# A change to a kernel

A Trainium2 kernel in raw Bass. Each change is traced through the code before it is run; then its result is given, and at the end why.

## The inputs

From the reference program:

~~~python
D_MODEL = 2048
BATCH = 1
SEQ = 256
DEPTH = 1
DEC_BATCH = 8
DEC_SEQ = 8
PAST_LEN = 2048
PAGE_SIZE = 128
MIX_WIDTH = D_MODEL // 2
RWKV_HEAD_DIM = 64
RWKV_HEADS = MIX_WIDTH // RWKV_HEAD_DIM
DECAY_RANK = 64
AAA_RANK = 64
GATE_RANK = 128
SGU_CHUNK = 128
SGU_GROUPS = 8
SGU_GROUP_DIM = MIX_WIDTH // SGU_GROUPS
XATTN_HEADS = 4
XATTN_HEAD_DIM = MIX_WIDTH // XATTN_HEADS
MEM_LEN = 256
N_BRANCH = 3
D_FF = 11 * D_MODEL // 4
CONV_WIDTH = 3
RMS_EPS = 1e-6
LN_EPS = 1e-5
GN_EPS = 64e-5
N_SHIFT = 3 * MIX_WIDTH + DECAY_RANK + AAA_RANK + GATE_RANK
N_IN = N_SHIFT + 2 * MIX_WIDTH + MIX_WIDTH + N_BRANCH * D_MODEL
kernel_name = 'rwkv7_sgu_memxattn_gated_hybrid_step'
_drawn_inputs = setup_inputs
def setup_inputs(seed: int = 0) -> dict:
    key = jax.random.key(seed)
    ks = iter(jax.random.split(key, 48))
    f32 = jnp.float32
    L, D, W, F2 = DEPTH, D_MODEL, MIX_WIDTH, 2 * D_FF
    nrm = lambda shape, s: jax.random.normal(next(ks), shape, f32) * s
    gain = lambda shape: 1.0 + nrm(shape, 0.05)
    return {
        'x_prompt': nrm((BATCH, SEQ, D), 1.0),
        'x_sample': nrm((DEC_BATCH, DEC_SEQ, D), 1.0),
        'mem_prompt': nrm((BATCH, MEM_LEN, D), 1.0),
        'state_wkv': nrm((L, DEC_BATCH, RWKV_HEADS, RWKV_HEAD_DIM, RWKV_HEAD_DIM), 0.3),
        'state_shift': nrm((L, DEC_BATCH, N_SHIFT), 1.0),
        'cache_mem_k': nrm((L, DEC_BATCH, MEM_LEN, XATTN_HEADS, XATTN_HEAD_DIM), 1.0),
        'cache_mem_v': nrm((L, DEC_BATCH, MEM_LEN, XATTN_HEADS, XATTN_HEAD_DIM), 1.0),
        'state_ffn_conv': nrm((L, DEC_BATCH, CONV_WIDTH - 1, F2), 1.0),
        'g_pre_mix': gain((L, D)),
        'w_in': nrm((L, D, N_IN), D ** -0.5),
        'mu_shift': jax.random.uniform(next(ks), (L, N_SHIFT), f32),
        'w0': jax.random.uniform(next(ks), (L, W), f32, -5.0, -0.5),
        'w_decay': nrm((L, DECAY_RANK, W), DECAY_RANK ** -0.5),
        'a0': nrm((L, W), 0.5),
        'w_aaa': nrm((L, AAA_RANK, W), AAA_RANK ** -0.5),
        'w_gate': nrm((L, GATE_RANK, W), GATE_RANK ** -0.5),
        'k_k': 0.85 + nrm((L, W), 0.05),
        'k_a': gain((L, W)),
        'r_k': nrm((L, RWKV_HEADS, RWKV_HEAD_DIM), 0.1),
        'lnx_w': gain((L, W)),
        'lnx_b': nrm((L, W), 0.02),
        'sgu_g': gain((L, W)),
        'sgu_b': nrm((L, W), 0.02),
        'w_s': nrm((L, SGU_GROUPS, SGU_CHUNK, SGU_CHUNK), SGU_CHUNK ** -0.5),
        'b_s': 1.0 + nrm((L, SGU_GROUPS, SGU_CHUNK), 0.1),
        'g_mem': gain((L, D)),
        'w_mem_k': nrm((L, D, W), D ** -0.5),
        'w_mem_v': nrm((L, D, W), D ** -0.5),
        'w_branch': nrm((L, N_BRANCH, W, D), W ** -0.5),
        'w_out': nrm((L, D, D), D ** -0.5),
        'g_post_mix': gain((L, D)),
        'g_pre_ffn': gain((L, D)),
        'w_up': nrm((L, D, F2), D ** -0.5),
        'conv_w': nrm((L, CONV_WIDTH, F2), CONV_WIDTH ** -0.5),
        'conv_b': nrm((L, F2), 0.02),
        'w_down': nrm((L, D_FF, D), D_FF ** -0.5),
        'g_post_ffn': gain((L, D)),
    }
def setup_inputs(seed=0):
    import zlib
    import numpy as np
    out = dict(_drawn_inputs(seed))
    spreads = {}
    factors = {'lnx_b': 6.371, 'sgu_b': 2.835, 'conv_b': 3.433}
    for name, (base, spread) in spreads.items():
        noise = np.random.default_rng([zlib.crc32(name.encode()), seed]).standard_normal(out[name].shape)
        drawn = base * np.exp(spread * noise) if base else spread * noise
        out[name] = __import__('jax').numpy.asarray(drawn.astype(out[name].dtype))
    for name, factor in factors.items():
        out[name] = (out[name] * factor).astype(out[name].dtype)
    return out
~~~

## The kernel

This version passes the check below. Parts that the changes do not touch are left out, as marked.

~~~python
from contextlib import ExitStack, contextmanager
import concourse.bass as bass
from concourse import mybir
F32 = mybir.dt.float32
F32R = mybir.dt.float32r
ALU = mybir.AluOpType
ACT = mybir.ActivationFunctionType
AX_X = mybir.AxisListType.X
ds = bass.ds
P = 128
D = 2048
KD = D // P
# ... lines 13 to 52 left out
class Prog:
# ... lines 54 to 65 left out
    def loop(self, start, end, per):
        with self.eng.Fori(start, end) as i:
# ... lines 68 to 71 left out
            before = dict(self.n)
            yield i
            got = {m: self.n[m] - before.get(m, 0) for m in self.n if self.n[m] != before.get(m, 0)}
# ... lines 75 to 78 left out
def hybrid_step(nc, A, O):
    ctx = ExitStack()
    with ctx:
# ... lines 82 to 353 left out
                        else:
                            pe.wait_ge(S("tok_normed"), 5)
                        x_transposes(pe, x_tok, k, bank[4 + k % 4]).then_inc(S("entry_ps"), 1)
                pe.wait_ge(S("lo_done"), u + 1)
                for tt in range(2):
                    t = 2 * g + tt
                    if u % 4 == 0:
                        bank_free(pe, t)
                    for k in range(4):
                        kk, r = 4 * (u % 4) + k, slice(128 * tt, 128 * tt + 128)
                        a_h, a_l = ah[:, kk, r], al_[:, kk, r]
                        w_h, w_l = hi[s][:, 512 * k:512 * k + 512], lo[s][:, 512 * k:512 * k + 512]
                        last = three(pe, bank[t % 4][:, :], a_h, a_l, w_h, w_l, kk == 0, kk == KD - 1)
                    last.then_inc(S("parts"), 1)
        def mem_act(act, aa):
            for u in range(16):
                hi_unit(act, u + 2)
                if 1 <= u <= 3:
                    j, m = u + 1, TS if u == 3 else P
                    act.wait_ge(S("x_in"), 48)
                    act.wait_ge(S("mem_lo"), 8)
                    aa.do(act.activation(mixf[0:m, 0:D], x_tok[u - 1], ACT.Square, accum_out=ss[0:m, j:j + 1]),
                          "sum_x" if u == 3 else None)
                if u % 4 == 3:
                    for t in range(2 * (u // 4), 2 * (u // 4) + 2):
                        tile_ready(act, u, part=t % 2 + 1)
                        if t == 0:
                            act.wait_ge(S("mem_lo"), 8)
                        if t >= 4:
                            act.wait_ge(S(f"mem_stored{t % 4}"), 16)
                        act.activation(mkv_stage[t % 4], bank[t % 4][:, :], ACT.Copy).then_inc(S(f"tile_out{t % 4}"), 1)
                if u == 3:
                    act.wait_ge(S("ms_ready"), 2)
                    aa.do(act.activation(rs[:, 2:5], ss[:, 2:5], ACT.Sqrt), "rms_ready")
        def mem_dve(dve, vv):
            def norm_x(j):
                m = TS if j == 2 else P
                vv.do(dve.tensor_scalar(x_tok[j], x_tok[j], rs[0:m, 2 + j:3 + j], None, ALU.mult), "tok_normed")
            for u in range(16):
                lo_unit(dve, u + 2)
                if u == 3:
                    dve.wait_ge(S("sum_x"), 1)
                    vv.do(dve.tensor_scalar(ss[:, 2:5], ss[:, 2:5], 1.0 / D, RMS_EPS, ALU.mult, ALU.add), "ms_ready")
                elif u == 4:
                    dve.wait_ge(S("rms_ready"), 2)
                    vv.do(dve.reciprocal(rs[:, 2:5], rs[:, 2:5]))
                    norm_x(0)
                elif u == 5:
                    norm_x(1)
                    norm_x(2)
                elif 7 <= u < 15:
                    for k in (2 * (u - 7), 2 * (u - 7) + 1):
                        dve.wait_ge(S("entry_ps"), 11 + k)
                        vv.do(dve.tensor_scalar(mix[:, k, :], bank[4 + k % 4][:, 0:T], pcol("g_pre_mix", k), None, ALU.mult), "x_g")
        def mem_pool(pool):
            for t in range(8):
                pool.wait_ge(S(f"tile_out{t % 4}"), t // 4 + 1)
                g, tt = t // 2, t % 2
                dst = O["mem_k"] if g < 2 else O["mem_v"]
                pool.dma_start(dst[128 * tt:128 * tt + 128, 512 * (g % 2):512 * (g % 2) + 512], mkv_stage[t % 4])\
                    .then_inc(S(f"mem_stored{t % 4}"), 16)
        def split_x_act(act, aa):
            act.wait_ge(S("x_g"), KD)
            tile_ready(act, 15)
            for c in range(4):
                aa.do(act.activation(ah[:, 4 * c:4 * c + 4, :], mix[:, 4 * c:4 * c + 4, :], ACT.Copy), "xn_hi")
            for t in range(4):
                act.wait_ge(S(f"mem_stored{t}"), 32)
        def split_x_dve(dve, vv):
            tile_ready(dve, 15)
            for c in range(4):
                dve.wait_ge(S("xn_hi"), c + 1)
                vv.do(dve.tensor_tensor(al_[:, 4 * c:4 * c + 4, :], mix[:, 4 * c:4 * c + 4, :], ah[:, 4 * c:4 * c + 4, :],
                                        ALU.subtract), "xn_lo")
            for t in range(4):
                dve.wait_ge(S(f"mem_stored{t}"), 32)
        ATT_B = [(f"sc{b}", f"ka{b}", f"pt{b}", f"kb{b}", f"oo{b}", f"ot{b}") for b in range(NB)]
        ATT_P = [(f"ps{n}", f"pp{n}", f"po{n}") for n in range(8)]
        UNITS_W, U_W, T_W = 34, U_GUQ + 16, T_GUQ + 16
        RW_ORDER = (12, 0, 4, 8, 1, 2, 3, 5, 6, 7, 9, 10, 11)
# ... lines 434 to 442 stand in the diff
        ORDER_RW.append("ps0")
        for n in range(8):
            ORDER_RW += ([f"ps{n + 1}"] if n < 7 else []) + [f"pp{n}", f"po{n}"]
        ORDER_RW += ["wz", "wq"]
        AT_STEP, _n = {}, 0
        for name in ORDER_RW:
            _n += STEPS_RW.get(name, 0)
            AT_STEP[name] = _n
        ALL_W = 8 * UNITS_W
        assert AT_STEP["kt0"] >= 66 and _n <= ALL_W, (AT_STEP, ALL_W)
        class Beside:
            def __init__(self, lag, unit, group):
                self.n, self.lag, self.unit, self.group = 0, lag, unit, group
            def due(self, step):
                while self.n < UNITS_W and 8 * (self.n + 1) + self.lag <= step:
                    self.unit(self.n)
                    if self.n % 2:
                        self.group(self.n // 2)
                    self.n += 1
            def before(self, name):
                self.due(AT_STEP[name])
        def beside_act(act):
            def unit(n):
                hi_unit(act, U_W + n + 2)
            def group(g):
                for c in range(2):
                    b = (T_W + 2 * g + c) % 4
                    tile_ready(act, U_W + 2 * g + 1, part=c + 1)
                    if g < 4:
                        act.activation(q[:, 2 * g + c, 0:T], bank[b][:, 0:T], ACT.Copy).then_inc(S(f"tile_out{b}"), 1)
                        continue
                    k = 2 * RW_ORDER[g - 4] + c
                    s8 = rw[:, k, TP:T].rearrange("p (b t) -> p b t", b=NB)
                    p8 = bank[b][:, TP:T].rearrange("p (b t) -> p b t", b=NB)
                    act.activation(rw[:, k, 0:TP], bank[b][:, 0:TP], ACT.Copy, scale=keep_mu[:, k:k + 1])
                    act.activation(s8[:, :, 1:TB], p8[:, :, 1:TB], ACT.Copy, scale=keep_mu[:, k:k + 1])
                    act.activation(last_t.rearrange("p (s k) -> p s k", s=NB + 1)[:, :, k],
                                   bank[b][:, TP - 1:T].rearrange("p (s t) -> p s t", t=1)[:, 0:65:8, 0], ACT.Copy)\
                       .then_inc(S("rw_part"), 1)
            return Beside(1, unit, group)
        def beside_dve(dve):
            def unit(n):
                lo_unit(dve, U_W + n + 2)
            def group(g):
                for c in range(2) if g >= 4 else ():
                    k, b = 2 * RW_ORDER[g - 4] + c, (T_W + 2 * g + c) % 4
                    mu = pcol("mu_shift", k)
                    dve.wait_ge(S("rw_part"), 2 * (g - 4) + c + 1)
                    dve.scalar_tensor_tensor(out=rw[:, k, 1:TP], in0=bank[b][:, 0:TP - 1], scalar=mu, in1=rw[:, k, 1:TP],
                                             op0=ALU.mult, op1=ALU.add)
                    s8 = rw[:, k, TP:T].rearrange("p (b t) -> p b t", b=NB)
                    p8 = bank[b][:, TP:T].rearrange("p (b t) -> p b t", b=NB)
                    dve.scalar_tensor_tensor(out=s8[:, :, 1:TB], in0=p8[:, :, 0:TB - 1], scalar=mu, in1=s8[:, :, 1:TB],
                                             op0=ALU.mult, op1=ALU.add)
                    dve.scalar_tensor_tensor(out=s8[:, :, 0], in0=p8[:, :, 0], scalar=keep_mu[:, k:k + 1], in1=s8[:, :, 0],
                                             op0=ALU.mult, op1=ALU.add).then_inc(S(f"tile_out{b}"), 1)
            return Beside(2, unit, group)
        wa_in, sg = qr[:, 0:T], qr[:, T:2 * T]
        s0t = qr[:, 896:1408].rearrange("p (b v) -> p b v", b=NB)
        alm = qr[:, 1408:1920].rearrange("p (b t) -> p b t", b=NB)
        st_pp = [qr[:, 1920:1984], qr[:, 1984:2048]]
        xs_, sa_ = qr[:, 2048:2112], qr[:, 2112:2176]
        be_t, ka_t, v_, alp, be, ka, rh, t_r, t_ad, t_bd, t_bo, t_rt, t_bk, t_cb, t_ck, bon = [wslot(n) for n in range(16)]
        v_t, t_a2, t_b2 = v_, be, ka
        sam = wk[:, 8 * T:8 * T + 512].rearrange("p (b v) -> p b v", b=NB)
        vtm = wk[:, 8 * T + 512:8 * T + 1024].rearrange("p (b v) -> p b v", b=NB)
        y_, ym, ysq = t_r, t_cb, t_ck
        cum, ldx, pt, tmp = be, ka, t_bk, t_bd
        rk = t_bo
        kkv, av = rw[:, 24, 0:T], rw[:, 25, 0:T]
        sq = qr[:, 2316:2636]
        wlr = qr[:, 640:896]
        pend_p, pend_s = qr[:, 2176:2180], qr[:, 2180:2188]
        sp_out = qr[0:64, 2188:2316]
        s_out = zz[0:64, 640:1664]
        s0raw = zz[64:128, 640:1664]
        RING = (4, 5, 7)
        PR = {}
        for _n in ["s0t", "bonus", "A", "B", "Bk", "Cb", "Ck", "beT", "kaT", "vT", "A2", "B2",
                   "R1", "RT1", "A4", "B4", "R2", "RT2", "Q", "QT", "Q2", "QT2", "QT4", "W1", "W2", "W3", "z", "za",
# ... lines 523 to 611 left out
        def wkv_start_dve(dve, vv, beside):
# ... lines 613 to 621 left out
            beside.before("wq")
# ... lines 623 to 764 left out
        def prepare_act(act, aa, j, ps=None, beside=None):
            if beside:
                beside.before("wq")
# ... lines 768 to 817 left out
        def wkv_start_pe(pe, steps):
# ... lines 819 to 821 left out
            products(STEPS_RW["wz"])
# ... lines 823 to 827 left out
            products(STEPS_RW["wq"])
# ... lines 829 to 832 left out
        def wkv_pe(pe, n):
            u, t = U_BR[n], T_BR[n]
            with pe.Fori(4 * n, 4 * n + 4) as i:
# ... lines 836 to 850 left out
                def begin(name, *needs):
# ... lines 852 to 858 left out
                    if p >= 3 and name != "g":
                        before = list(PR)[p - 3]
                        if before in OUT:
                            need.append(OUT[before])
                        else:
                            wait("low_out", 2 * i + 3 + (before == "za"))
# ... lines 865 to 1039 left out
        def sgu_dve(dve, vv, beside):
            for t in range(4):
                dve.wait_ge(S(f"tile_out{t}"), T_W // 4)
            beside.before("g1")
# ... lines 1044 to 1049 left out
            beside.before("rep")
# ... lines 1051 to 1060 left out
            for g in range(8):
                beside.before(f"gate{g}")
# ... lines 1063 to 1068 left out
        def sgu_act(act, aa, beside):
# ... lines 1070 to 1072 left out
            beside.before("g1")
# ... lines 1074 to 1079 left out
            for f in range(6):
                beside.before(f"vt{f}")
# ... lines 1082 to 1084 left out
            beside.before("gate7")
# ... lines 1086 to 1090 left out
        def sgu_pe(pe, steps):
            def end(ins):
                ins.then_inc(S("sgu_ps"), 1)
            def products(name):
                for _ in range(STEPS_RW.get(name, 0)):
# ... lines 1096 to 1166 left out
                values(b)
        def score_bank(n):
            return bank[7 if n >= NB and (n - NB) % 2 else 4]
        def softmax_max(dve, vv, n, n_ps):
            dve.wait_ge(S("at_ps"), n_ps)
            vv.do(dve.tensor_reduce(mx, score_bank(n)[:, 0:MEM], AX_X, ALU.max))
            vv.do(dve.tensor_scalar(nmx, mx, -XSCALE, None, ALU.mult), "nmax")
        def softmax_scale(dve, vv, n):
            dve.wait_ge(S("exp_done"), n + 1)
            vv.do(dve.reciprocal(rinv, rsum))
            vv.do(dve.tensor_scalar(pr_, pr_, rinv, None, ALU.mult), "p_ready")
        KT_BANK = (6, 7, 4, 6)
        KT_PS = (2, 3, 5, 6)
        def attn_dve(dve, vv, beside):
            def queries(b):
                vv.do(dve.tensor_copy(qb, q[:, :, TP + 8 * b:TP + 8 * b + 32]), "qb")
            beside.before("kt0")
            for t in range(4):
                dve.wait_ge(S(f"tile_out{t}"), T_RW // 4)
            queries(0)
            for b in range(NB):
                base = at_base(b)
                beside.before(f"sc{b}")
                softmax_max(dve, vv, b, base + 1)
                softmax_scale(dve, vv, b)
                if b + 1 < NB:
                    queries(b + 1)
                beside.before(f"pt{b}")
                dve.wait_ge(S("at_ps"), base + 4)
                vv.do(dve.tensor_copy(pr_t, bank[5][:, 0:MEM]), "at_v")
                beside.before(f"oo{b}")
                dve.wait_ge(S("at_ps"), base + 7)
                vv.do(dve.tensor_copy(o_tok, bank[7][:, 0:MEM]), "at_v")
                beside.before(f"ot{b}")
                dve.wait_ge(S("at_ps"), base + 8)
                o = bank[5][:, 0:256].rearrange("p (d h t) -> p h d t", d=2, h=4)[:, :, :, 0:8]
                vv.do(dve.tensor_copy(q[:, :, TP + 8 * b:TP + 8 * b + 8].rearrange("p (h d) t -> p h d t", d=2), o), "at_v")
            base = at_base(NB)
            beside.before("ps0")
            softmax_max(dve, vv, NB, base + 1)
            for n in range(8):
                h, t = n // 2, n % 2
                ahead = 1 if n < 7 else 0
                softmax_scale(dve, vv, NB + n)
                beside.before(f"pp{n}")
                dve.wait_ge(S("at_ps"), base + 3 * n + 2 + ahead)
                vv.do(dve.tensor_copy(pr_t, bank[5][:, 0:MEM]), "at_v")
                if ahead:
                    softmax_max(dve, vv, NB + n + 1, base + 3 * n + 2)
                beside.before(f"po{n}")
                dve.wait_ge(S("at_ps"), base + 3 * n + 3 + ahead)
                vv.do(dve.tensor_copy(q[:, 2 * h:2 * h + 2, 128 * t:128 * t + 128],
                                      bank[6][:, 0:256].rearrange("p (d t) -> p d t", d=2)), "at_v")
                if n >= 2 and n % 2 == 0:
                    split_heads_dve(dve, vv, n // 2 - 1)
                if n == 5:
                    dve.wait_ge(S("sig_g"), 3)
                    vv.do(dve.tensor_scalar(sg, sg, 0.5, 0.5, ALU.mult, ALU.add), "low_ready")
        def attn_act(act, aa, beside):
            def kts(b, f):
                act.wait_ge(S("at_ps"), at_base(b - 1) + KT_PS[f] if b else f + 1)
                aa.do(act.activation(kts_[b % 2][:, 2 * f:2 * f + 2, :], bank[KT_BANK[f]][:, :].rearrange("p (d m) -> p d m", d=2),
                                     ACT.Copy), "kt_out")
            def exps(n):
                act.wait_ge(S("nmax"), n + 1)
                aa.do(act.activation(pr_, score_bank(n)[:, 0:MEM], ACT.Exp, bias=nmx, scale=XSCALE, accum_out=rsum), "exp_done")
            act.wait_ge(S("sguv_stored"), 16)
            beside.before("kt0")
            for f in range(4):
                kts(0, f)
            for b in range(NB):
                beside.before(f"sc{b}")
                exps(b)
                beside.before(f"ka{b}")
                kts(b + 1, 0)
                kts(b + 1, 1)
                beside.before(f"kb{b}")
                kts(b + 1, 2)
                kts(b + 1, 3)
            for n in range(8):
                beside.before(f"pp{n - 1}" if n else "ps0")
                exps(NB + n)
                if n >= 2 and n % 2 == 0:
                    split_heads_act(act, aa, n // 2 - 1)
                if n == 4:
                    low_act(act, aa)
            beside.before("wz")
            split_heads_act(act, aa, 3)
        def attn_pe(pe, steps):
            def end(ins):
                ins.then_inc(S("at_ps"), 1)
            def products(name):
                for _ in range(STEPS_RW.get(name, 0)):
                    next(steps, None)
            def keys(b, f):
                if b and f == 0:
                    pe.wait_ge(S(f"k_in{b % 2}"), 16 * (b // 2 + 1))
                    pe.wait_ge(S("kt_out"), 4 * b)
                if f == 1 and b:
                    pe.wait_ge(S("at_v"), max(3 * (b - 1) - 1, 0))
                if f == 3:
                    pe.wait_ge(S("kt_out"), 4 * b + 1)
                for a in range(2):
                    for m in range(2):
                        c = 128 * (2 * f + a)
                        last = pe.transpose(bank[KT_BANK[f]][:, 256 * a + 128 * m:256 * a + 128 * m + 128], (kb if b else vb)[:, m, c:c + 128], ident[:, :])
                end(last)
            def turn_p(n, nv):
                pe.wait_ge(S("p_ready"), n + 1)
                pe.wait_ge(S("at_v"), nv)
                for m in range(2):
                    last = pe.transpose(bank[5][:, 128 * m:128 * m + 128], pr_[:, 128 * m:128 * m + 128], ident[:, :])
                end(last)
            pe.wait_ge(S("q_pad"), 1)
            products("kt0")
            pe.wait_ge(S("gated"), 8)
            pe.wait_ge(S("k_in0"), 16)
            for f in range(4):
                keys(0, f)
            for b in range(NB):
                kt = kts_[b % 2]
                products(f"sc{b}")
                pe.wait_ge(S("kt_out"), 4 * (b + 1))
                if b:
                    pe.wait_ge(S("exp_done"), b)
                pe.wait_ge(S("qb"), b + 1)
                for h in range(XH):
                    for d in range(2):
                        last = pe.matmul(bank[4][32 * h:32 * h + 32, 0:MEM], qb[:, 2 * h + d, :], kt[:, 2 * h + d, :],
                                         start=d == 0, stop=d == 1)
                end(last)
                products(f"ka{b}")
                keys(b + 1, 0)
                keys(b + 1, 1)
                products(f"pt{b}")
                turn_p(b, 3 * b)
                products(f"kb{b}")
                pe.wait_ge(S("exp_done"), b + 1)
                keys(b + 1, 2)
                keys(b + 1, 3)
                products(f"oo{b}")
                pe.wait_ge(S("at_v"), 3 * b + 1)
                pe.wait_ge(S("v_in"), 16 * (b + 1))
                pe.wait_ge(S("kt_out"), 4 * (b + 1) + 2)
                for h in range(XH):
                    for m in range(2):
                        last = pe.matmul(bank[7][32 * h:32 * h + 32, 0:256], pr_t[:, 128 * m + 32 * h:128 * m + 32 * h + 32],
                                         vb[:, m, 256 * h:256 * h + 256], start=m == 0, stop=m == 1)
                end(last)
                products(f"ot{b}")
                pe.wait_ge(S("at_v"), 3 * b + 2)
                for d in range(2):
                    last = pe.transpose(bank[5][:, 128 * d:128 * d + 128], o_tok[:, 128 * d:128 * d + 128], ident[:, :])
                end(last)
            kt = kts_[NB % 2]
            def scores(n):
                h, t = n // 2, n % 2
                products(f"ps{n}")
                if n == 0:
                    pe.wait_ge(S("kt_out"), 4 * (NB + 1))
                pe.wait_ge(S("exp_done"), NB + max(n - 1, 0))
                if n == 1:
                    pe.wait_ge(S("at_v"), 3 * NB)
                for d in range(2):
                    last = pe.matmul(score_bank(NB + n)[:, 0:MEM], q[:, 2 * h + d, 128 * t:128 * t + 128], kt[:, 2 * h + d, :],
                                     start=d == 0, stop=d == 1)
                end(last)
            scores(0)
            for n in range(8):
# ... lines 1336 to 1340 left out
                products(f"po{n}")
# ... lines 1342 to 1413 left out
        def start_squares_dve(dve, before):
            for n in range(2):
                dve.memset(red, 0.0).then_inc(S("squares_added"), 1)
                dve.wait_ge(S("squares_added"), before + n + 1)
# ... lines 1418 to 1917 left out
~~~

## The check

Each version is built for the chip and then run in the instruction-level simulator with its race detector on. The run must end, and the outputs must be finite and agree with the reference within bounds. A version can fail by a data race, a semaphore race, a deadlock, NaN or inf, wrong values, a read of memory that it has not written, or a refusal by the build. The simulator fills memory that was never written with NaN and refuses most reads of bytes that still belong to an earlier tile.

## Change 1, to the kernel above

~~~diff
--- before.py
+++ after.py
@@ -434,9 +434,9 @@
         STEPS_RW = {"g1": 2, "rep": 8, "vt0": 19, "vt2": 1, "vt4": 2, "vt5": 2, "gate0": 5, "gate2": 1, "gate4": 3, "gate5": 3, "gate6": 3,
                     "gate7": 3, "kt0": 14, "wz": 2, "wq": 3}
         for sc, ka_, pt_, kb_, oo, ot in ATT_B:
-            STEPS_RW.update({sc: 2, ka_: 2, pt_: 2, kb_: 2, oo: 1, ot: 2})
+            STEPS_RW.update({sc: 3, ka_: 4, oo: 4})
         for n, (ps_, pp_, po_) in enumerate(ATT_P):
-            STEPS_RW.update({ps_: 2, pp_: 2, po_: 2})
+            STEPS_RW.update({pp_: 3, po_: 3})
         ORDER_RW = ["g1", "rep"] + [f"vt{f}" for f in range(6)] + [f"gate{g}" for g in range(8)] + ["kt0"]
         for names in ATT_B:
             ORDER_RW += names
~~~

### Trace

1. Diff, two hunks' worth in one.
 - `STEPS_RW.update({sc: 3, ka_: 4, oo: 4})`: steps per batch name, formerly 2,2,2,2,1,2.
 - `STEPS_RW.update({pp_: 3, po_: 3})`: formerly 2 each for ps, pp, po.
 - Touched through `AT_STEP` and `products(name)`: where PE runs the beside matmul steps, and where ACT and DVE run `Beside` units (semaphores `rw_part`, `tile_out0..3`, hi and lo units, banks 0..3).

2. Names and totals. `STEPS_RW.get(name, 0)` in both `products` and the `AT_STEP` loop tolerates missing names; `STEPS_RW["wz"]` and `["wq"]` still exist. Up to kt0: 2+8+19+1+2+2 = 34, plus 18 for the gates, plus 14 = 66, so the assert `>= 66` holds. Batches: 11*8 = 88 as before. Prompt chunks: 6*8 = 48 as before. With wz and wq the total is 207, below 272. No build refusal from these counts.

3. Batch phase, S = step count at batch start. New marks: sc S+3, ka = pt = kb S+7, oo = ot S+11, next sc S+14. PE runs 4 steps before `keys(b + 1, 0)`. ACT calls `before` at sc, ka, kb; DVE at sc, pt, oo, ot. Can ACT wait on a PE operation past its own mark? `exps(b)` follows sc; `kts(b + 1, 0)` follows ka at S+7; `kts(b + 1, 3)` follows kb at S+7, where `keys(b + 1, 3)` stands. No.

4. Does DVE in the batch phase need an ACT group that ACT has not reached? DVE at pt has S+7 and ACT reaches S+7 at ka with no DVE result needed beyond `nmax`. DVE at oo has S+11; ACT, after `kts(b + 1, 3)`, goes straight to sc of the next batch, S+14, and its due loop issues the earlier groups first. For b = 0: 73, 77, 80; for b = 7: S = 143, 150, 154, 157 (then ps0 = 154, no further sc). After b = 7 ACT calls `before("ps0")` with 154, equal to DVE's ot mark 154. This phase closes on `beside.before(f"sc{b}")` and `before("ps0")`.
 Correction: for b = 7 no further sc reaches S+14; the mark ACT calls is ps0 = 154, which suffices.

5. Prompt phase marks. ps0 = 154. Then pp_n = 157+6n and po_n = 160+6n: pp1 163, po1 166, pp3 175, po3 178, pp5 187, po5 190. In the passing version ps0 = 156, pp_n = 160+6n, po_n = 162+6n: pp3 178, po3 180.

6. ACT order in that phase: at n it calls `before(f"pp{n - 1}")`, `exps(NB + n)`, then for n = 2, 4, 6 `split_heads_act(act, aa, n // 2 - 1)`. DVE at n calls `before(pp n)`, copies `pr_t`, does `softmax_max`, calls `before(po n)`, and only then copies `bank[6]` into `q[:, 2 * h:2 * h + 2, 128 * t:...]`. The question is whether `before(po n)` on DVE needs a group that ACT issues only after that copy.

7. The lags are `Beside(1, ...)` on ACT and `Beside(2, ...)` on DVE. A unit ending at step 8m is taken by ACT when 8m+1 <= mark, by DVE when 8m+2 <= mark. DVE runs ahead at po_n if 8m+1 > pp_n and 8m+2 <= po_n.
 - n = 1: 8m in 163..164. None.
 - n = 3: 8m in 175..176. m = 22 gives 176.
 - n = 5: 8m in 187..188. None.
 In the passing version the windows are the single values 166, 178 and 190, none a multiple of 8, which explains why it runs.

8. Follow m = 22. It is unit n = 21, odd, so `self.group(10)` runs. DVE in `before("po3")`: 176+2 = 178 <= 178, so it executes `dve.wait_ge(S("rw_part"), 2 * (g - 4) + c + 1)` = 13. ACT after `before("pp3")` with mark 175: 177 <= 175 is false, so only groups up to 9 were issued (unit 19, 161), leaving `rw_part` at 12. ACT's next `before` is pp4, mark 181, at n = 5.

9. Between them ACT at n = 4 does `exps(12)`, which is met because `softmax_max(12)` precedes DVE's `before("po3")`, and then `split_heads_act(1)`. Head 1 is `q[:, 2:4, :]`, whose columns 128:256 are written by DVE's copy at n = 3, after the blocked wait. The body of `split_heads_act` is left out; a split of head 1 has to wait for that copy's `at_v`, since its source is otherwise unwritten by it, and the printed call order (n = 4 for chunks 2 and 3) fits. ACT then waits for DVE and DVE for ACT's `rw_part` 13. PE cannot help: `rw_part` is incremented only in ACT's group.

10. Other places. PE's own steps for po3 (up to 178) need unit 22's hi and lo parts, issued with n = 20 at 169 and 170, both under 175, so PE is not the first stop. ACT's final `before("wz")` precedes `split_heads_act(3)`, so n = 7 is safe.

11. Ranking: the ACT and DVE cycle at po3 follows from fixed program order on both engines, so it occurs on every schedule, subject only to the unseen wait inside `split_heads_act`. No race or value fault is met sooner. The forecast is a deadlock, DVE at `rw_part` >= 13 and ACT at the head 1 split.

Verdict before the run: it deadlocks (chance of passing: 6 in 100).

### Result

The version deadlocked.

~~~text
DeadlockException: Deadlock detected!
simulate(): machine quiescent with 5 timeline(s) still parked — deadlock:
  Core 0: DVE waits for ACT, ACT waits for DVE.
  The program has branches, so an instruction said to be still to come may never run.
  Core 0: DVE is stuck at I-3418 (EventSemaphore, just before kernel.py:165): hi_done (Sem145) is 55 and must be >= 56. ACT I-1713 (Activation, kernel.py:159) would add 1, but comes 8 instructions after I-1699, where ACT is stuck; 56 more instructions would add to it.
  Core 0: ACT is stuck at I-1699 (EventSemaphore, just before kernel.py:1352): at_v (Sem120) is 31 and must be >= 32. DVE I-3429 (TensorCopy, kernel.py:1218) would add 1, but comes 8 instructions after I-3418, where DVE is stuck; 8 more instructions would add to it.
  Core 0: PL is stuck at I-219 (DMACopy, kernel.py:544): heads_lo (Sem122) is 1 and must be >= 2. DVE I-3448 (TensorTensor, kernel.py:1355) would add 1, but comes 20 instructions after I-3418, where DVE is stuck; 2 more instructions would add to it.
  Core 0: SP is stuck at I-630 (EventSemaphore, just before kernel.py:149): hi_done (Sem145) is 55 and must be >= 56. ACT I-1713 (Activation, kernel.py:159) would add 1, but comes 8 instructions after I-1699, where ACT is stuck; 56 more instructions would add to it.
  Core 0: PE is stuck at I-9043 (EventSemaphore, just before kernel.py:1278): p_ready (Sem215) is 12 and must be >= 13. DVE I-3434 (TensorScalarPtr, kernel.py:1177) would add 1, but comes 11 instructions after I-3418, where DVE is stuck; 3 more instructions would add to it.
~~~

## Trying a fix

Steps 7 to 9 found this cycle. DVE stops earlier than `rw_part`: unit 21 at `po3` needs `hi_done` 56. ACT awaits `at_v` 32, chunk 3's second copy. ACT must issue `po{n - 1}` work before each split; the new step counts stay.

~~~diff
--- before.py
+++ after.py
@@ -1248,4 +1248,5 @@
                 exps(NB + n)
                 if n >= 2 and n % 2 == 0:
+                    beside.before(f"po{n - 1}")
                     split_heads_act(act, aa, n // 2 - 1)
                 if n == 4:
~~~

Mark 178 admits unit 21 on ACT, since 177 <= 178, so DVE gets `hi_done` 56 and `rw_part` and reaches its copy. PE already waits for `p_ready` 13, past `po3`, so the bank tiles ACT needs are ready. At n = 2 and 6 the call adds no unit. Units 22 to 24 pair up without a cycle. A race hidden in the later, partly unprinted phase is the remaining risk. Chance of passing: 88 in 100.

The patched version passed the check.

The pass bears out the cycle; the patched version was not run on a chip. The patch cures it and keeps all step counts. The cause's "ACT must issue `po{n - 1}` work before each split" is too broad: only n = 4 needs it, and the head 3 split already has `before("wz")`. Given up: the head 1 split now waits behind unit 21 and group 10. That PE was past `po3` rests partly on left-out lines.

## Why change 1 failed

The rule comes from the code: each engine runs its program in order, so ACT must reach unit 21 before a split whose input DVE copies only after that unit. In the passing kernel pp3 = 178, so ACT had issued unit 21 already; the windows 166, 178 and 190 hold no multiple of 8. A chip would hang too: the Trainium skill's page "Debugging Trainium Hangs" names unsatisfiable semaphore waits as a cause.

The trace in hindsight. The forecast was right, and step 7 with m = 22 decided it. Step 8 is false in "so it executes `dve.wait_ge(S("rw_part")...` = 13": `due` calls `self.unit(self.n)` before `self.group(self.n // 2)`, so DVE stops first in `lo_unit`. Step 9 repeats it with "DVE for ACT's `rw_part` 13", and step 11 with "DVE at `rw_part` >= 13". The unit, the mark and the partner engine are right. Step 9 rested on the left-out body of `split_heads_act`; the message settles it. The recounted totals (66, 88, 48, 207) and the new marks hold. Step 5's formulas for the passing version, pp_n = 160+6n and po_n = 162+6n, hold only up to n = 6: no ps8 exists, so pp7 is 200 and po7 is 202. The windows at n = 1, 3 and 5 are not affected. The patched version leaves those marks alone and adds a point at which ACT reaches po3.

To carry over. When step counts that place interleaved work are redistributed, recompute each engine's marks with its lag, and check that no unit falls to the consumer at a mark the producer reaches only after waiting for that consumer's later result.
